# A change to a kernel

A Trainium2 kernel in Tile for eight cores. Each change is traced through the code before it is run; then its result is given, and at the end why.

## The inputs

From the reference program:

~~~python
D_MODEL = 1024
BATCH = 1
SEQ = 128
DEPTH = 1
DEC_BATCH = 1
DEC_SEQ = 512
PAST_LEN = 128
GRID_W = 64
N_HEADS = 8
QK_NOPE = 64
QK_ROPE = 32
V_HEAD = 64
Q_LORA = 256
KV_LORA = 128
ROPE_AXIS = QK_ROPE // 2
ROPE_BASE = 10000.0
ATTN_SCALE = (QK_NOPE + QK_ROPE) ** -0.5
Q_BLOCK = 128
D_CONV = D_MODEL
CONV_W = 3
N_GROUPS = 4
EXP_PER_GROUP = 8
N_EXPERTS = N_GROUPS * EXP_PER_GROUP
TOP_K = 2
D_EXPERT = 256
EPS = 1e-6
IN_COLS = 3 * D_CONV + Q_LORA + KV_LORA + QK_ROPE + 2 * D_MODEL
kernel_name = "hybrid_dit_conv_mla_hmoe_step"
_drawn_inputs = setup_float32
def setup_float32(seed: int = 0) -> dict:
    key = jax.random.key(0)
    ks = jax.random.split(key, 32)
    f32 = jnp.float32
    def nrm(k, shape, scale):
        return jax.random.normal(k, shape, f32) * scale
    def gain(k, shape):
        return 1.0 + 0.05 * jax.random.normal(k, shape, f32)
    L = DEPTH
    return {
        'x_prompt': nrm(ks[0], (BATCH, SEQ, D_MODEL), 1.0),
        'x_sample': nrm(ks[1], (DEC_BATCH, DEC_SEQ, D_MODEL), 1.0),
        'cache_ckv': nrm(ks[2], (DEC_BATCH, DEPTH, PAST_LEN, KV_LORA), 1.0),
        'cache_krope': nrm(ks[3], (DEC_BATCH, DEPTH, PAST_LEN, QK_ROPE), 1.0),
        'c': nrm(ks[4], (DEC_BATCH, D_MODEL), 1.0),
        'c_ctx': nrm(ks[5], (D_MODEL,), 1.0),
        'norm1': gain(ks[6], (L, D_MODEL)),
        'w_ada': nrm(ks[7], (L, D_MODEL, 6 * D_MODEL), D_MODEL ** -0.5),
        'b_ada': nrm(ks[8], (L, 6 * D_MODEL), 0.02),
        'w_in': nrm(ks[9], (L, D_MODEL, IN_COLS), D_MODEL ** -0.5),
        'conv_w': nrm(ks[10], (L, CONV_W, D_CONV), CONV_W ** -0.5),
        'w_conv_out': nrm(ks[11], (L, D_CONV, D_MODEL), D_CONV ** -0.5),
        'q_norm': gain(ks[12], (L, Q_LORA)),
        'w_uq': nrm(ks[13], (L, Q_LORA, N_HEADS * (QK_NOPE + QK_ROPE)), Q_LORA ** -0.5),
        'kv_norm': gain(ks[14], (L, KV_LORA)),
        'w_ukv': nrm(ks[15], (L, KV_LORA, N_HEADS * (QK_NOPE + V_HEAD)), KV_LORA ** -0.5),
        'w_o': nrm(ks[16], (L, N_HEADS * V_HEAD, D_MODEL), (N_HEADS * V_HEAD) ** -0.5),
        'w_mix_out': nrm(ks[17], (L, D_MODEL, D_MODEL), D_MODEL ** -0.5),
        'norm2': gain(ks[18], (L, D_MODEL)),
        'w_grp': nrm(ks[19], (L, D_MODEL, N_GROUPS), D_MODEL ** -0.5),
        'w_exp': nrm(ks[20], (L, D_MODEL, N_EXPERTS), D_MODEL ** -0.5),
        'w_up': nrm(ks[21], (L, N_EXPERTS, D_MODEL, D_EXPERT), D_MODEL ** -0.5),
        'w_gate': nrm(ks[22], (L, N_EXPERTS, D_MODEL, D_EXPERT), D_MODEL ** -0.5),
        'w_down': nrm(ks[23], (L, N_EXPERTS, D_EXPERT, D_MODEL), D_EXPERT ** -0.5),
        'final_norm': gain(ks[24], (D_MODEL,)),
    }
def setup_float32(seed=0):
    import zlib
    import numpy as np
    out = dict(_drawn_inputs(seed))
    spreads = {}
    factors = {'cache_ckv': 3.464, 'cache_krope': 5.759, 'q_norm': 8.0}
    for name, (base, spread) in spreads.items():
        noise = np.random.default_rng([zlib.crc32(name.encode()), seed]).standard_normal(out[name].shape)
        drawn = base * np.exp(spread * noise) if base else spread * noise
        out[name] = __import__('jax').numpy.asarray(drawn.astype(out[name].dtype))
    for name, factor in factors.items():
        out[name] = (out[name] * factor).astype(out[name].dtype)
    return out
def setup_inputs():
    return {k: jnp.asarray(v).astype(jnp.bfloat16) for k, v in setup_float32(0).items()}
~~~

## The kernel

This version passes the check below. Parts that the changes do not touch are left out, as marked.

~~~python
from types import SimpleNamespace
import numpy as np
from concourse import mybir
import concourse.bass as bass
from concourse.kernels.custom_comms.mesh import tile_mesh_einops_device
from concourse.masks import make_identity
BF = mybir.dt.bfloat16
F32 = mybir.dt.float32
ACT = mybir.ActivationFunctionType
ALU = mybir.AluOpType
AX = mybir.AxisListType
G8 = [list(range(8))]
MESH = ("core_a", "core_b", "hbm")
EPS = 1e-6
SCALE = 96.0 ** -0.5
def input_shard_spec():
    return {
        "w_conv_out": (None, None, MESH),
        "w_o": (None, None, MESH),
        "w_uq": (None, None, MESH),
        "w_ukv": (None, None, MESH),
    }
def _tables():
    inv = 1.0 / (10000.0 ** (np.arange(0, 16, 2, dtype=np.float32) / 16.0))
    pos = np.arange(512)
    ang = np.stack([(pos // 64)[:, None] * inv, (pos % 64)[:, None] * inv], 1).astype(np.float32)
    cos = np.repeat(np.cos(ang)[:, :, None, :], 2, axis=2).reshape(512, 32)
    sin = np.repeat(np.sin(ang)[:, :, None, :], 2, axis=2).reshape(512, 32)
    own = np.zeros((8, 80, 64), np.float32)
    own[:, :16, :32] = 1.0
    own[:, 16:, :32] = cos.reshape(8, 64, 32)
    own[:, 16:, 32:] = (sin * np.tile(np.repeat([-1.0, 1.0], 8), 2)).reshape(8, 64, 32)
    qt = np.zeros((64, 640), np.float32)
    qt[:32, :512] = cos.T
    qt[32:, :512] = sin.T
    qt[:32, 512:] = 1.0
    moe = np.zeros((128, 160), np.float32)
    moe[:80, 0:80] = np.triu(np.ones((80, 80)), 1)
    ids = np.arange(80)[:, None] * 8 + np.arange(8)
    moe[:80, 80:88] = ids
    moe[:80, 88:96] = ids - 1024.0
    moe[:, 97] = 1024.0
    moe[:, 98:102] = 8.0 ** np.arange(4)
    moe[:, 102:106] = np.arange(4) * 0.125
    moe[:, 106:110] = np.arange(4)
    moe[:, 112:144] = np.arange(32)
    return own.reshape(640, 64), qt, moe
def kernel(tc, ins, outs):
    nc = tc.nc
    I32, U32, F16 = mybir.dt.int32, mybir.dt.uint32, mybir.dt.float16
# ... lines 51 to 54 left out
    hd = nc.dram_tensor("h2_rows", [80, 8, 1024], BF)
    yd = nc.dram_tensor("y_rows", [640, 1024], BF)
    class InOrder:
        def __init__(self, engine):
            self.engine, self.last = engine, None
        def __getattr__(self, name):
            fn = getattr(self.engine, name)
            def call(*a, **kw):
                one = fn(*a, **kw)
                if InOrder.on:
                    if self.last is not None:
                        tc.add_manual_dep(one.ins, self.last.ins.name, mybir.DependencyInfo(mybir.DependencyClass.NoSync, mybir.DependencyReason.DATA), reason="program order")
                    self.last = one
                return one
            return call
    InOrder.on = True
    V, A, P, T, Y = (InOrder(e) for e in (nc.vector, nc.scalar, nc.gpsimd, nc.tensor, nc.sync))
    def mesh(out, in_, fence=False, **kw):
        tile_mesh_einops_device(tc, out, in_, replica_groups=G8, **kw)
        if fence:
            one = next(i for i in reversed(nc.cur_bb.bb.instructions) if "RemoteDMA" in type(i).__name__)
            P.last = SimpleNamespace(ins=one)
    with tc.sbuf_pool(name="sb", bufs=1) as sb, tc.psum_pool(name="ps", bufs=1) as pp:
        def S(shape, dt=BF, name=None, **kw):
            return sb.tile(shape, dt, name=name, **kw)
        def PB(name, dt=F32):
            return pp.tile([128, 1024], dt, name=name, tag="b2", bufs=3)
        def PS(name, dt=F32):
            return pp.tile([128, 512], dt, name=name, tag="b1", bufs=2)
        hist = []
        gate = [None]
        def load(dst, src, depth=3):
            d = Y.dma_start(dst, src)
            if gate[0] is not None:
                tc.add_manual_dep(d.ins, gate[0].ins.name, mybir.DependencyInfo(mybir.DependencyClass.Sync, mybir.DependencyReason.DATA), reason="behind an exchange")
                gate[0] = None
            if len(hist) >= depth:
                tc.add_manual_dep(d.ins, hist[-depth].ins.name, mybir.DependencyInfo(mybir.DependencyClass.Sync, mybir.DependencyReason.DATA), reason="pace")
            hist.append(d)
            return d
# ... lines 95 to 99 left out
        idb = S([128, 128], name="idb")
        make_identity(nc, idb[:])
        idf = S([128, 128], F32, name="idf")
        V.tensor_copy(idf[:], idb[:])
        pid = nc.sync.partition_id()
# ... lines 105 to 109 left out
        A.activation(tdum[:], mh[:], ACT.Tanh)
        def warm(n, big=False):
            pw = PB("pw") if big else PS("pw")
            for i in range(n):
                T.matmul(pw[:, 0:128], lhsT=ones[:], rhs=ones[:], start=True, stop=True)
        vr = S([56, 128], name="vr")
        vr2 = S([22, 128], name="vr2")
        for nm, lo, hi in (("norm2", 0, 8), ("final_norm", 8, 16), ("q_norm", 16, 18), ("kv_norm", 18, 19)):
# ... lines 118 to 120 left out
        win = ins["w_in"][0].rearrange("(k p) n -> p k n", p=128)
# ... lines 122 to 128 left out
        wl = S([128, 8, 416], name="wl", tag="X6")
        load(wl[:, 0:4], win[:, 0:4, 3072:3488], 4)
        Y.dma_start(vr2[19:22, :], ins["conv_w"][0, :, bass.ds(pid * 128, 128)])
        def rsqrt(y, ms):
            return P.tensor_tensor(y, ms, mh[0:y.shape[0], 0:y.shape[1]], ALU.pow)
        def modpart(w, nm, tag, **kw):
            ps = PS(tag)
            for m in range(nm):
                for k in range(8):
                    T.matmul(ps[:, 4 * m:4 * m + 4], lhsT=w[:, k, m * 128:(m + 1) * 128], rhs=scT[:, k, :], start=(k == 0), stop=(k == 7))
            snd = S([128, nm * 4], F32, name=tag + "s")
            gate[0] = V.tensor_copy(snd[:], ps[:, 0:nm * 4])
            rcv = S([128, 8, nm * 4], F32, name=tag + "r")
            mesh(rcv[:], snd[:], repeat="R p f -> S p R f", **kw)
            return rcv
        def modsum(rcv, n, bias, name):
            t = S([128, n, 2], F32, name=name)
            r4 = rcv[:].rearrange("p r (j c) -> p (r j) c", c=4)
            V.tensor_tensor(t[:], r4[:, :, 0:2], r4[:, :, 2:4], ALU.add)
            V.tensor_tensor(t[:], t[:], bias.unsqueeze(2).broadcast_to([128, n, 2]), ALU.add)
            return t
        warm(28)
        pc = PS("pc", BF)
        T.transpose(pc[:, 0:16], cr[:], idb[0:16, 0:16])
        th = S([128, 16], F32, name="th")
        A.activation(th[:], pc[:, 0:16], ACT.Tanh, scale=0.5)
        sc32 = S([128, 16], F32, name="sc32")
        V.scalar_tensor_tensor(sc32[:], th[:], 1.0, pc[:, 0:16], ALU.add, ALU.mult)
        scT = S([128, 8, 4], name="scT")
        scv = sc32[:].rearrange("p (c k) -> p c k", c=2)
        schi = scT[:, :, 0:2].rearrange("p k c -> p c k")
        V.tensor_scalar(schi, scv, 0.5, None, ALU.mult)
        V.scalar_tensor_tensor(scT[:, :, 2:4].rearrange("p k c -> p c k"), scv, 0.5, schi, ALU.mult, ALU.subtract)
        m1 = modpart(wa1, 2, "m1")
        load(wl[:, 4:8], win[:, 4:8, 3072:3488], 4)
        rown = S([80, 64], F32, name="rown")
        Y.dma_start(rown[:], d_own[bass.ds(pid * 80, 80), :])
        wcv = S([128, 3, 8, 128], name="wcv", tag="X7")
        wuq = S([128, 2, 128], name="wuq")
        load(wuq[:, :, 0:96], ins["w_uq"][0].rearrange("(k p) n -> p k n", p=128))
        wukv = S([128, 128], name="wukv")
        load(wukv[:], ins["w_ukv"][0])
        for i in (1, 2):
            for hf in range(2):
                load(wcv[:, i, 4 * hf:4 * hf + 4], win[:, 4 * hf:4 * hf + 4, bass.ds(pid * 128 + i * 1024, 128)])
        junk = S([128, 512], F32, name="junk")
        so = S([80, 2], F32, name="so")
        A.activation(junk[0:80, :], xo[:, 0:512], ACT.Square, scale=1.0 / 32, accum_out=so[:, 0:1])
        junk2 = S([80, 512], name="junk2", tag="tz")
        V.scalar_tensor_tensor(junk2[:], xo[:, 512:1024], 1.0 / 1024, xo[:, 512:1024], ALU.mult, ALU.mult, accum_out=so[:, 1:2])
        ro = S([80, 2], F32, name="ro")
        V.scalar_tensor_tensor(so[:, 0:1], so[:, 0:1], EPS, so[:, 1:2], ALU.add, ALU.add)
        rsqrt(ro[:, 0:1], so[:, 0:1])
        pv = PS("pv", BF)
        T.transpose(pv[:, 0:56], vr[:], idb[0:56, 0:56])
        vT = S([128, 80], F32, name="vT")
        V.tensor_copy(vT[:, 0:56], pv[:, 0:56])
        dro = S([80, 2, 80], name="dro")
        V.tensor_scalar(dro[:, 0], idb[0:80, 0:80], ro[:, 0:1], None, ALU.mult)
        V.scalar_tensor_tensor(dro[:, 1], idb[0:80, 0:80], ro[:, 0:1], dro[:, 0], ALU.mult, ALU.subtract)
        pxo = PB("pxo")
        for k in range(8):
            o = (k // 4) * 512 + (k % 4) * 80
            for i in range(2):
                T.matmul(pxo[:, o:o + 80], lhsT=xo[:, k * 128:(k + 1) * 128], rhs=dro[:, i], start=(i == 0), stop=(i == 1))
        pv2 = PS("pv2", BF)
        T.transpose(pv2[:, 0:22], vr2[:], idb[0:22, 0:22])
        warm(18)
        mod1 = modsum(m1, 16, vT[:, 0:16], "mod1")
        a1 = S([128, 8, 2], F32, name="a1")
        V.scalar_tensor_tensor(a1[:], mod1[:, 8:16, :], 1.0, vT[:, 48:56].unsqueeze(2).broadcast_to([128, 8, 2]), ALU.add, ALU.mult)
        def pyv(ps):
            return ps[:].rearrange("p (b f) -> p b f", b=2)[:, :, 0:320].rearrange("p b (k t) -> p b k t", k=4)
        hoT = S([128, 8, 80], name="hoT")
        hoL = S([128, 8, 80], name="hoL", tag="tz")
        ho32 = S([128, 8, 80], F32, name="ho32", tag="f3")
        for b in range(2):
            ks = slice(4 * b, 4 * b + 4)
            for c, lo, hi in ((0, 16, 80), (1, 0, 16)):
                V.tensor_tensor(ho32[:, ks, lo:hi], pyv(pxo)[:, b, :, lo:hi], a1[:, ks, c:c + 1].broadcast_to([128, 4, hi - lo]), ALU.mult)
            for c, lo, hi in ((0, 16, 80), (1, 0, 16)):
                gate[0] = (V if b else P).tensor_tensor(hoT[:, ks, lo:hi], ho32[:, ks, lo:hi], mod1[:, ks, c:c + 1].broadcast_to([128, 4, hi - lo]), ALU.add)
        hT = S([128, 8, 8, 80], name="hT", tag="X2")
        mesh(hT[:].rearrange("p r k t -> p r (k t)"), hoT[:].rearrange("p k t -> p (k t)"), fence=True, repeat="R p f -> S p R f")
        V.tensor_tensor(ho32[:], ho32[:], hoT[:], ALU.subtract)
        for c, lo, hi in ((0, 16, 80), (1, 0, 16)):
            V.tensor_tensor(hoL[:, :, lo:hi], ho32[:, :, lo:hi], mod1[:, 0:8, c:c + 1].broadcast_to([128, 8, hi - lo]), ALU.add)
        V.tensor_copy(vT[:, 56:78], pv2[:, 0:22])
        cch = S([128, 256], name="cch")
        P.memset(cch[:, 128:192], 0.0)
        Y.dma_start(cch[:, 0:128], ins["cache_ckv"][0, 0])
        for i in range(2):
            Y.dma_start(cch[:, 192 + 32 * i:224 + 32 * i], ins["cache_krope"][0, 0])
        for hf in range(2):
            load(wcv[:, 0, 4 * hf:4 * hf + 4], win[:, 4 * hf:4 * hf + 4, bass.ds(pid * 128, 128)])
        mc = S([128, 160], F32, name="mc")
        Y.dma_start(mc[:], d_moe[:, :])
        zz = S([128, 1024], name="zz", tag="f4")
        V.memset(zz[:], 0.0)
        lat = S([80, 512], F32, name="lat", tag="tlat")
        P.memset(lat[:, 384:448], 0.0)
        lgain = S([128, 4], F32, name="lgain")
        V.memset(lgain[:, 3:4], 1.0)
        V.tensor_copy(lgain[:, 0:3], vT[:, 72:75])
        pl = PS("pl")
        for i, src in enumerate((hoT, hoL)):
            for k in range(8):
                T.matmul(pl[0:80, 0:416], lhsT=src[:, k, :], rhs=wl[:, k, :], start=(i + k == 0), stop=(i + k == 8))
        sl = S([80, 2], F32, name="sl")
        A.activation(junk[0:80, 0:256], pl[0:80, 0:256], ACT.Square, scale=1.0 / 16, accum_out=sl[:, 0:1])
        A.activation(junk[0:80, 256:384], pl[0:80, 256:384], ACT.Square, scale=128.0 ** -0.5, accum_out=sl[:, 1:2])
        rl = S([80, 2], F32, name="rl")
        V.tensor_scalar(sl[:], sl[:], EPS, None, ALU.add)
        rsqrt(rl[:], sl[:])
        halves = lambda v: v.rearrange("p (a h j) -> p a h j", a=2, h=2)
        kt1 = S([80, 32], F32, name="kt1")
        kt2 = S([80, 32], F32, name="kt2")
        V.tensor_tensor(kt1[:], pl[0:80, 384:416], rown[:, 0:32], ALU.mult)
        for h in range(2):
            V.tensor_tensor(halves(kt2[:])[:, :, h], halves(pl[0:80, 384:416])[:, :, 1 - h], halves(rown[:, 32:64])[:, :, h], ALU.mult)
        V.tensor_tensor(lat[:, 448:512].rearrange("p (a d) -> p a d", a=2), kt1[:].unsqueeze(1).broadcast_to([80, 2, 32]), kt2[:].unsqueeze(1).broadcast_to([80, 2, 32]), ALU.add)
        V.tensor_scalar(lat[:, 0:256], pl[0:80, 0:256], rl[:, 0:1], None, ALU.mult)
        V.tensor_scalar(lat[:, 256:384], pl[0:80, 256:384], rl[:, 1:2], None, ALU.mult)
        def proj(w, name, ps=None, ks=range(8)):
            ps = PB(name) if ps is None else ps
            for k in ks:
                T.matmul(ps[:, 0:512], lhsT=w[:, k, :], rhs=hT[:, :, k, 16:80], start=(k == 0), stop=(k == 7))
                T.matmul(ps[:, 512:640], lhsT=w[:, k, :], rhs=hT[:, :, k, 0:16], start=(k == 0), stop=(k == 7))
            return ps
        warm(28)
        pcg = proj(wcv[:, 1], "pcg", None, range(2))
        plt = PS("plt")
        for b in range(4):
            T.transpose(plt[:, b * 80:(b + 1) * 80], lat[:, b * 128:(b + 1) * 128], idf[0:80, 0:80])
        latT = S([128, 4, 80], name="latT")
        gate[0] = V.tensor_tensor(latT[:], plt[:, 0:320].rearrange("p (b t) -> p b t", b=4), lgain[:].unsqueeze(2).broadcast_to([128, 4, 80]), ALU.mult)
        la = S([128, 8, 4, 80], name="la")
        mesh(la[:].rearrange("p r b t -> p r (b t)"), latT[:].rearrange("p b t -> p (b t)"), fence=True, repeat="R p f -> S p R f")
        rq = S([128, 640], F32, name="rq")
        load(rq[64:128, :], d_q[:, :])
        wr = S([128, 8, 36], name="wr")
        Y.dma_start(wr[:, :, 0:4], ins["w_grp"][0].rearrange("(k p) n -> p k n", p=128))
        Y.dma_start(wr[:, :, 4:36], ins["w_exp"][0].rearrange("(k p) n -> p k n", p=128))
        wg = S([128, 2, 8, 128], name="wg", tag="X8")
        for i in range(2):
            for hf in range(2):
                load(wg[:, i, 4 * hf:4 * hf + 4], win[:, 4 * hf:4 * hf + 4, bass.ds(pid * 128 + 3488 + i * 1024, 128)])
        wa2 = S([128, 8, 512], name="wa2", tag="X5")
        for i in range(4):
            load(wa2[:, 2 * i:2 * i + 2, :], wad[:, 2 * i:2 * i + 2, bass.ds(pid * 512 + 2048, 512)])
        wco = S([128, 8, 128], name="wco")
        load(wco[:], ins["w_conv_out"][0].rearrange("(k p) n -> p k n", p=128))
        wo = S([64, 8, 128], name="wo")
        load(wo[:], ins["w_o"][0].rearrange("(h p) n -> p h n", p=64))
        wmx = S([128, 8, 1024], name="wmx", tag="X4")
        wmv = ins["w_mix_out"][0].rearrange("(k p) n -> p k n", p=128)
# ... lines 285 to 288 left out
        def load_expert(g):
            for i, nm in enumerate(("w_gate", "w_up")):
                src = ins[nm][0, bass.ds(pid + g * 8, 1)].rearrange("o (k p) f -> (o p) k f", p=128)
                for hf in range(2):
                    load(wgu[:, g, i, 4 * hf:4 * hf + 4], src[:, 4 * hf:4 * hf + 4], 3 if g < 2 else 2)
            src = ins["w_down"][0, bass.ds(pid + g * 8, 1)].rearrange("o (k p) d -> (o p) k d", p=128)
            for f in range(2):
                load(wdn[:, g, f], src[:, f], 3 if g < 2 else 2)
        for g in range(2):
            load_expert(g)
        for i in range(5):
            load(yd[i * 128:(i + 1) * 128, :], zz[:], 2)
        U = S([128, 644], F32, name="U", tag="f1")
        for lo, hi in ((0, 1), (513, 515), (643, 644)):
            P.memset(U[:, lo:hi], 0.0)
        pct = PS("pct", BF)
        for b in range(2):
            T.transpose(pct[:, b * 128:(b + 1) * 128], cch[:, b * 128:(b + 1) * 128], idb[:])
        cT = S([128, 768], name="cT")
        A.activation(cT[:, 512:640], pct[:, 0:128], ACT.Copy)
        qa = S([128, 640], name="qa")
        ka = S([128, 768], name="ka")
        kw = [A.activation(ka[64:128, 512:640], pct[64:128, 128:256], ACT.Copy)]
        proj(wcv[:, 1], "pcg", pcg, range(2, 8))
        cg = S([128, 640], name="cg", tag="tcg")
        A.activation(cg[:], pcg[:, 0:640], ACT.Copy)
        pu = proj(wcv[:, 2], "pu", None, range(4))
        qsw = wuq[:, :, 96:128].rearrange("p k (a h j) -> p k a h j", a=2, h=2)
        qrw = wuq[:, :, 64:96].rearrange("p k (a h j) -> p k a h j", a=2, h=2)
        for a in range(2):
            P.tensor_scalar(qsw[:, :, a, 0, :], qrw[:, :, a, 1, :], -1.0, None, ALU.mult)
            P.tensor_copy(qsw[:, :, a, 1, :], qrw[:, :, a, 0, :])
        pk = PB("pk")
        T.matmul(pk[0:64, 0:512], lhsT=wukv[:, 0:64], rhs=la[:, :, 2, 16:80], start=True, stop=True)
        T.matmul(pk[0:64, 512:640], lhsT=wukv[:, 0:64], rhs=cT[:, 512:640], start=True, stop=True)
        T.matmul(pk[0:64, 640:768], lhsT=wukv[:, 0:64], rhs=la[:, :, 2, 0:16], start=True, stop=True)
        pq = PB("pq")
        for kk in range(2):
            T.matmul(pq[:, 0:512], lhsT=wuq[:, kk, :], rhs=la[:, :, kk, 16:80], start=(kk == 0), stop=(kk == 1))
            T.matmul(pq[:, 512:640], lhsT=wuq[:, kk, :], rhs=la[:, :, kk, 0:16], start=(kk == 0), stop=(kk == 1))
        kw.append(A.activation(ka[0:64, :], pk[0:64, 0:768], ACT.Copy))
        kv = [V.tensor_copy(ka[64:128, 0:512].rearrange("p (r t) -> p r t", r=8), la[64:128, :, 3, 16:80])]
        kv.append(V.tensor_copy(ka[64:128, 640:768].rearrange("p (r t) -> p r t", r=8), la[64:128, :, 3, 0:16]))
        for a in kv:
            for b in kw:
                tc.declare_no_dep(a.ins, b.ins, reason="other rows of the keys")
        qv = V.tensor_tensor(qa[64:128, :], pq[64:128, 0:640], rq[64:128, :], ALU.mult)
        proj(wcv[:, 2], "pu", pu, range(4, 8))
        qw = A.activation(qa[0:64, :], pq[0:64, 0:640], ACT.Copy)
        tc.declare_no_dep(qw.ins, qv.ins, reason="other rows of the queries")
        P.tensor_copy(cT[:, 0:512].rearrange("p (r t) -> p r t", r=8), la[:, :, 2, 16:80])
        P.tensor_copy(cT[:, 640:768].rearrange("p (r t) -> p r t", r=8), la[:, :, 2, 0:16])
        V.tensor_tensor(U[:, 1:513], pu[:, 0:512], cg[:, 0:512], ALU.mult)
        V.tensor_tensor(U[:, 515:643], pu[:, 512:640], cg[:, 512:640], ALU.mult)
        cv = S([128, 644], F32, name="cv", tag="f2")
        A.activation(cv[:, 1:643], U[:, 1:643], ACT.Copy, scale=vT[:, 76:77])
        oT = S([64, 640], name="oT")
        st = {}
        def s0(j):
            nk, k0 = (640, 0) if j < 4 else (128, 640)
            qs = slice(j * 128, (j + 1) * 128)
            pS = PB("pS")
            T.matmul(pS[:, 0:min(nk, 512)], lhsT=qa[:, qs], rhs=ka[:, k0:k0 + min(nk, 512)], start=True, stop=True)
            if nk > 512:
                T.matmul(pS[:, 512:640], lhsT=qa[:, qs], rhs=ka[:, 512:640], start=True, stop=True)
            mx = S([128, 4], F32, name="mx%d" % j)
            V.tensor_reduce(mx[:, 0:1], pS[:, 0:nk], AX.X, ALU.max)
            V.tensor_scalar(mx[:, 1:2], mx[:, 0:1], -SCALE, None, ALU.mult)
            pn = S([128, 640], name="pn", tag="pn", bufs=2)
            A.activation(pn[:, 0:nk], pS[:, 0:nk], ACT.Exp, scale=SCALE, bias=mx[:, 1:2], accum_out=mx[:, 2:3])
            st[j] = (nk, k0, mx, pn)
        def s1(j):
            nk, k0, mx, pn = st[j]
            pt = pp.tile([128, 1024], BF, name="pt", tag="b1", bufs=2)
            for b in range(nk // 128):
                T.transpose(pt[:, b * 128:(b + 1) * 128], pn[:, b * 128:(b + 1) * 128], idb[:])
            pT = S([128, 640], name="pT", tag="pT", bufs=2)
            if j % 2:
                A.activation(pT[:, 0:nk], pt[:, 0:nk], ACT.Copy)
            else:
                V.tensor_copy(pT[:, 0:nk], pt[:, 0:nk])
            st[j] = (nk, k0, mx, pT)
        def s2(j):
            nk, k0, mx, pT = st[j]
            po = PS("po")
            for b in range(nk // 128):
                T.matmul(po[:, 0:64], lhsT=pT[:, b * 128:(b + 1) * 128], rhs=va[:, k0 // 128 + b, :], start=(b == 0), stop=(b == nk // 128 - 1))
            on = S([128, 64], name="on", tag="on", bufs=2)
            V.reciprocal(mx[:, 3:4], mx[:, 2:3])
            V.tensor_scalar(on[:], po[:, 0:64], mx[:, 3:4], None, ALU.mult)
            st[j] = on
        def s3(j):
            pot = PS("pot", BF)
            T.transpose(pot[0:64, 0:128], st[j][:], idb[:])
            V.tensor_copy(oT[:, j * 128:(j + 1) * 128], pot[0:64, 0:128])
        def z_out(pbg):
            z = S([128, 640], name="z", tag="tz")
            V.tensor_tensor(z[:, 0:512], pbg[:, 0:512], cv[:, 1:513], ALU.mult)
            V.tensor_tensor(z[:, 512:640], pbg[:, 512:640], cv[:, 515:643], ALU.mult)
            za = S([128, 8, 640], name="za", tag="X1")
            mesh(za[:], z[:], fence=True, repeat="R p f -> S p R f")
            return za
        tg = S([128, 2, 640], F32, name="tg", tag="X7")
        def gate_out(i, ps):
            A.activation(tg[:, i, :], ps[:, 0:640], ACT.Tanh, scale=0.5)
        pf = {}
        def fill(w, name, q):
            if q == 0:
                pf[name] = PB(name)
            proj(w, name, pf[name], range(2 * q, 2 * q + 2))
        def fb(q):
            fill(wcv[:, 0], "pbg", q)
        def fg(i, q):
            fill(wg[:, i], "pg%d" % i, q)
            if q == 3:
                gate_out(i, pf["pg%d" % i])
        s0(0)
        s0(1)
        pvv = PS("pvv")
        for j in range(6):
            T.matmul(pvv[:, j * 64:(j + 1) * 64], lhsT=cT[:, j * 128:(j + 1) * 128], rhs=wukv[:, 64:128], start=True, stop=True)
        va = S([128, 6, 64], name="va")
        A.activation(va[:], pvv[:, 0:384].rearrange("p (j d) -> p j d", j=6), ACT.Copy)
        def tap(i):
            V.scalar_tensor_tensor(cv[:, 1:643], U[:, i:642 + i], vT[:, 75 + i:76 + i], cv[:, 1:643], ALU.mult, ALU.add)
        tap(0)
        fb(0)
        fb(1)
        s1(0)
        s0(2)
        tap(2)
        fb(2)
        s1(1)
        s2(0)
        s0(3)
        fb(3)
        s1(2)
        s2(1)
        s3(0)
        s0(4)
        za = z_out(pf["pbg"])
        s1(3)
        fg(0, 0)
        s2(2)
        s3(1)
        fg(0, 1)
        fg(0, 2)
        s1(4)
        s2(3)
        s3(2)
        fg(0, 3)
        m2 = modpart(wa2, 4, "m2", stream="side")
        gate[0] = None
        s2(4)
        s3(3)
        fg(1, 0)
        s3(4)
        oa = S([64, 8, 640], name="oa", tag="X3")
        mesh(oa[:], oT[:], fence=True, repeat="R p f -> S p R f")
        mod2 = modsum(m2, 32, vT[:, 16:48], "mod2")
        a2 = S([128, 8, 2], F32, name="a2")
        V.scalar_tensor_tensor(a2[:], mod2[:, 16:24, :], 1.0, vT[:, 56:64].unsqueeze(2).broadcast_to([128, 8, 2]), ALU.add, ALU.mult)
        def expand(src, mul, name):
            t = S([128, 8, 80], F32, name=name)
            for c, lo, hi in ((1, 0, 16), (0, 16, 80)):
                A.activation(t[:, :, lo:hi], src[:, :, c:c + 1].broadcast_to([128, 8, hi - lo]), ACT.Copy, scale=mul)
            return t
        g1e = expand(mod2[:, 0:8, :], 0.5, "g1e")
        s2e = expand(mod2[:, 8:16, :], 1.0, "s2e")
        a2e = expand(a2[:], 1.0, "a2e")
        g2e = expand(mod2[:, 24:32, :], 1.0, "g2e")
        for q in range(1, 4):
            fg(1, q)
        pyc = PB("pyc")
        for k in range(8):
            T.matmul(pyc[:, 0:512], lhsT=wco[:, k, :], rhs=za[:, k, 0:512], start=(k == 0), stop=(k == 7))
            T.matmul(pyc[:, 512:640], lhsT=wco[:, k, :], rhs=za[:, k, 512:640], start=(k == 0), stop=(k == 7))
        yc = S([128, 640], F32, name="yc", tag="f1")
        V.scalar_tensor_tensor(yc[:], tg[:, 0, :], 1.0, pyc[:, 0:640], ALU.add, ALU.mult)
        def natural(src, dst, nm):
            pn_ = PB(nm)
            for k in range(8):
                T.transpose(pn_[0:80, k * 128:(k + 1) * 128], src[:, k, :], idf[:])
            A.activation(dst, pn_[0:80, :], ACT.Copy)
        pxr = PB("pxr", BF)
        for k in range(8):
            T.transpose(pxr[:, k * 80:(k + 1) * 80], xo[:, k * 128:(k + 1) * 128], idb[0:80, 0:80])
        xoT = S([128, 8, 80], name="xoT")
        A.activation(xoT[:].rearrange("p k t -> p (k t)"), pxr[:, 0:640], ACT.Copy)
        ym = S([128, 640], F32, name="ym", tag="f2")
        mg = S([128, 8, 80], name="mg", tag="tlat")
# ... lines 480 to 553 left out
        CA = S([80, 12, 4], F32, name="CA")
# ... lines 555 to 594 left out
        CB = S([80, 12, 4], F32, name="CB")
        CC = S([80, 12, 4], F32, name="CC")
# ... lines 597 to 613 left out
        qs = S([80, 5, 8], F16, name="qs")
# ... lines 615 to 621 left out
        def index(c, j, q):
            V.tensor_tensor(oh[:, c], iot[:, j * 128:(j + 1) * 128].unsqueeze(1).broadcast_to([80, 8, 128]), q.unsqueeze(2).broadcast_to([80, 8, 128]), ALU.is_equal)
            ps = PS("ppid")[:, 0:2]
            for r in range(8):
                T.matmul(ps, lhsT=oh[:, c, r, :], rhs=idw[:, r, :], start=(r == 0), stop=(r == 7))
            nm = "%d_%d" % (c, j)
            ix = S([128, 2], U32, name="ix" + nm)
            V.tensor_tensor(ix[:], ps[:, 0:2], mc[:, 96:98], ALU.add)
            gat = P.indirect_dma_start(hg[:, c, :], None, hrows, bass.IndirectOffsetOnAxis(ap=ix[:, 0:1], axis=0), bounds_check=639, oob_is_err=False)
            return ix, gat
        def a1_rows(c):
            b = c % 4
            pt = pp.tile([128, 1024], BF, name="pt", tag="b1", bufs=2)
            for k in range(8):
                T.transpose(pt[:, k * 128:(k + 1) * 128], hg[:, c, k * 128:(k + 1) * 128], idb[:])
            V.tensor_copy(hgT[:, b, 0:512], pt[:, 0:512])
            A.activation(hgT[:, b, 512:1024], pt[:, 512:1024], ACT.Copy)
        def a2_up(c, wgu_k):
            b = c % 4
            pgu = PB("pgu")
            for k in range(8):
                T.matmul(pgu[:, 0:512], lhsT=hgT[:, b, k * 128:(k + 1) * 128], rhs=wgu_k(k), start=(k == 0), stop=(k == 7))
            eth = S([128, 256], F32, name="eth", tag="eth", bufs=2)
            A.activation(eth[:], pgu[:, 0:256], ACT.Tanh, scale=0.5)
            V.scalar_tensor_tensor(eth[:], eth[:], 1.0, pgu[:, 0:256], ALU.add, ALU.mult)
            ea = S([128, 256], name="ea", tag="ea", bufs=2)
            V.scalar_tensor_tensor(ea[:], eth[:], 0.5, pgu[:, 256:512], ALU.mult, ALU.mult)
            return ea
        def b1_mid(ea):
            pa = PS("pa", BF)
            for f in range(2):
                T.transpose(pa[:, f * 128:(f + 1) * 128], ea[:, f * 128:(f + 1) * 128], idb[:])
            eT = S([128, 256], name="eT", tag="eT", bufs=2)
            V.tensor_copy(eT[:], pa[:, 0:256])
            return eT
# ... lines 657 to 672 left out
        def wg_of(g):
            return lambda k: wgu[:, g, :, k, :]
        def wd_of(g):
            return lambda f, hf: wdn[:, g, f, hf * 512:(hf + 1) * 512]
# ... lines 677 to 679 left out
        def over_capacity():
            V.scalar_tensor_tensor(fl[:, 3], fl[:, 1], -128.0, pcnt[:], ALU.mult, ALU.add)
            V.tensor_scalar(fl[:, 4], fl[:, 3], 128.5, None, ALU.is_gt)
            for j in (2, 3, 4):
                V.scalar_tensor_tensor(fl[:, 4], fl[:, 3], 128.0 * j + 0.5, fl[:, 4], ALU.is_gt, ALU.add)
            V.tensor_tensor(fl[:, 2], fl[:, 4], mc[:, 98:102], ALU.mult)
            V.tensor_reduce(fs[:, 2:3], fl[:, 2], AX.X, ALU.add)
            V.tensor_copy(xi[:, 1:2], fs[0:1, 2:3])
            V.scalar_tensor_tensor(qo[:], fl[0:80, 1].unsqueeze(2).broadcast_to([80, 4, 8]), -128.0, qs[:, 0:4], ALU.mult, ALU.add)
# ... lines 689 to 693 left out
        gate[0] = idx[0][1]
# ... lines 695 to 730 left out
        code = nc.values_load(xi[0:1, 1:2], min_val=0, max_val=4096)
        InOrder.on = False
# ... lines 733 to 739 left out
        InOrder.on = True
        V.last = A.last = P.last = T.last = Y.last = None
# ... lines 742 to 745 left out
        s3 = S([80, 8], F32, name="s3")
# ... lines 747 to 772 left out
~~~

## The check

Each version is built for the chip and then run in the instruction-level simulator with its race detector on. The run must end, and the outputs must be finite and agree with the reference within bounds. A version can fail by a data race, a semaphore race, a deadlock, NaN or inf, wrong values, a read of memory that it has not written, or a refusal by the build. The simulator fills memory that was never written with NaN and refuses most reads of bytes that still belong to an earlier tile. Tile gives a tile its slot at its first write; tiles of one tag take their slots in the order in which the code first writes them, while other ready work may be reordered; a deadlock over slots is found when the kernel is built. The race detector takes semaphore waits and drains, with what follows from them, as order. Queue order serves between TensorE's matmuls and transposes, except in the row-tile case below; on another engine it does not order a compute instruction's write after an earlier compute instruction's read, whatever the distance. It also counts as data races, when nothing orders them, two engines on one PSUM bank and 32-partition quadrant, reads included; two matmuls from different row tiles of one tiling mode into one bank and quadrant; and two Pool instructions in which different Q7 cores both read or both write the same 16 partitions, the cores being counted from each operand's start partition. A wait on an engine's compute instruction covers its earlier compute instructions. Most reads of SBUF or PSUM bytes last written under another tensor's name are refused, padding included.

## Change 1, to the kernel above

~~~diff
--- before.py
+++ after.py
@@ -44,7 +44,7 @@
     moe[:, 102:106] = np.arange(4) * 0.125
     moe[:, 106:110] = np.arange(4)
     moe[:, 112:144] = np.arange(32)
-    return own.reshape(640, 64), qt, moe
+    return own.reshape(640, 64), qt * np.float32(SCALE), moe
 def kernel(tc, ins, outs):
     nc = tc.nc
     I32, U32, F16 = mybir.dt.int32, mybir.dt.uint32, mybir.dt.float16
@@ -159,6 +159,7 @@
         schi = scT[:, :, 0:2].rearrange("p k c -> p c k")
         V.tensor_scalar(schi, scv, 0.5, None, ALU.mult)
         V.scalar_tensor_tensor(scT[:, :, 2:4].rearrange("p k c -> p c k"), scv, 0.5, schi, ALU.mult, ALU.subtract)
+        warm(7)
         m1 = modpart(wa1, 2, "m1")
         load(wl[:, 4:8], win[:, 4:8, 3072:3488], 4)
         rown = S([80, 64], F32, name="rown")
@@ -168,9 +169,10 @@
         load(wuq[:, :, 0:96], ins["w_uq"][0].rearrange("(k p) n -> p k n", p=128))
         wukv = S([128, 128], name="wukv")
         load(wukv[:], ins["w_ukv"][0])
-        for i in (1, 2):
+        def load_conv(i):
             for hf in range(2):
                 load(wcv[:, i, 4 * hf:4 * hf + 4], win[:, 4 * hf:4 * hf + 4, bass.ds(pid * 128 + i * 1024, 128)])
+        load_conv(1)
         junk = S([128, 512], F32, name="junk")
         so = S([80, 2], F32, name="so")
         A.activation(junk[0:80, :], xo[:, 0:512], ACT.Square, scale=1.0 / 32, accum_out=so[:, 0:1])
@@ -181,6 +183,7 @@
         rsqrt(ro[:, 0:1], so[:, 0:1])
         pv = PS("pv", BF)
         T.transpose(pv[:, 0:56], vr[:], idb[0:56, 0:56])
+        warm(16)
         vT = S([128, 80], F32, name="vT")
         V.tensor_copy(vT[:, 0:56], pv[:, 0:56])
         dro = S([80, 2, 80], name="dro")
@@ -193,7 +196,7 @@
                 T.matmul(pxo[:, o:o + 80], lhsT=xo[:, k * 128:(k + 1) * 128], rhs=dro[:, i], start=(i == 0), stop=(i == 1))
         pv2 = PS("pv2", BF)
         T.transpose(pv2[:, 0:22], vr2[:], idb[0:22, 0:22])
-        warm(18)
+        warm(26)
         mod1 = modsum(m1, 16, vT[:, 0:16], "mod1")
         a1 = S([128, 8, 2], F32, name="a1")
         V.scalar_tensor_tensor(a1[:], mod1[:, 8:16, :], 1.0, vT[:, 48:56].unsqueeze(2).broadcast_to([128, 8, 2]), ALU.add, ALU.mult)
@@ -210,17 +213,19 @@
                 gate[0] = (V if b else P).tensor_tensor(hoT[:, ks, lo:hi], ho32[:, ks, lo:hi], mod1[:, ks, c:c + 1].broadcast_to([128, 4, hi - lo]), ALU.add)
         hT = S([128, 8, 8, 80], name="hT", tag="X2")
         mesh(hT[:].rearrange("p r k t -> p r (k t)"), hoT[:].rearrange("p k t -> p (k t)"), fence=True, repeat="R p f -> S p R f")
-        V.tensor_tensor(ho32[:], ho32[:], hoT[:], ALU.subtract)
-        for c, lo, hi in ((0, 16, 80), (1, 0, 16)):
-            V.tensor_tensor(hoL[:, :, lo:hi], ho32[:, :, lo:hi], mod1[:, 0:8, c:c + 1].broadcast_to([128, 8, hi - lo]), ALU.add)
+        for b, E in ((1, V), (0, P)):
+            ks = slice(4 * b, 4 * b + 4)
+            E.tensor_tensor(ho32[:, ks], ho32[:, ks], hoT[:, ks], ALU.subtract)
+            for c, lo, hi in ((0, 16, 80), (1, 0, 16)):
+                E.tensor_tensor(hoL[:, ks, lo:hi], ho32[:, ks, lo:hi], mod1[:, ks, c:c + 1].broadcast_to([128, 4, hi - lo]), ALU.add)
         V.tensor_copy(vT[:, 56:78], pv2[:, 0:22])
         cch = S([128, 256], name="cch")
         P.memset(cch[:, 128:192], 0.0)
         Y.dma_start(cch[:, 0:128], ins["cache_ckv"][0, 0])
         for i in range(2):
             Y.dma_start(cch[:, 192 + 32 * i:224 + 32 * i], ins["cache_krope"][0, 0])
-        for hf in range(2):
-            load(wcv[:, 0, 4 * hf:4 * hf + 4], win[:, 4 * hf:4 * hf + 4, bass.ds(pid * 128, 128)])
+        load_conv(2)
+        load_conv(0)
         mc = S([128, 160], F32, name="mc")
         Y.dma_start(mc[:], d_moe[:, :])
         zz = S([128, 1024], name="zz", tag="f4")
@@ -231,35 +236,39 @@
         V.memset(lgain[:, 3:4], 1.0)
         V.tensor_copy(lgain[:, 0:3], vT[:, 72:75])
         pl = PS("pl")
-        for i, src in enumerate((hoT, hoL)):
-            for k in range(8):
-                T.matmul(pl[0:80, 0:416], lhsT=src[:, k, :], rhs=wl[:, k, :], start=(i + k == 0), stop=(i + k == 8))
+        for i, (src, k) in enumerate([(hoT, k) for k in range(8)] + [(hoL, k) for k in (4, 5, 6, 7, 0, 1, 2, 3)]):
+            T.matmul(pl[0:80, 0:416], lhsT=src[:, k, :], rhs=wl[:, k, :], start=(i == 0), stop=(i == 15))
         sl = S([80, 2], F32, name="sl")
-        A.activation(junk[0:80, 0:256], pl[0:80, 0:256], ACT.Square, scale=1.0 / 16, accum_out=sl[:, 0:1])
-        A.activation(junk[0:80, 256:384], pl[0:80, 256:384], ACT.Square, scale=128.0 ** -0.5, accum_out=sl[:, 1:2])
+        sqa = [A.activation(junk[0:80, 0:256], pl[0:80, 0:256], ACT.Square, scale=1.0 / 16, accum_out=sl[:, 0:1]),
+               A.activation(junk[0:80, 256:384], pl[0:80, 256:384], ACT.Square, scale=128.0 ** -0.5, accum_out=sl[:, 1:2])]
+        lcp = [V.tensor_copy(lat[:, 0:384], pl[0:80, 0:384])]
         rl = S([80, 2], F32, name="rl")
         V.tensor_scalar(sl[:], sl[:], EPS, None, ALU.add)
         rsqrt(rl[:], sl[:])
         halves = lambda v: v.rearrange("p (a h j) -> p a h j", a=2, h=2)
         kt1 = S([80, 32], F32, name="kt1")
         kt2 = S([80, 32], F32, name="kt2")
-        V.tensor_tensor(kt1[:], pl[0:80, 384:416], rown[:, 0:32], ALU.mult)
+        lcp.append(V.tensor_tensor(kt1[:], pl[0:80, 384:416], rown[:, 0:32], ALU.mult))
         for h in range(2):
-            V.tensor_tensor(halves(kt2[:])[:, :, h], halves(pl[0:80, 384:416])[:, :, 1 - h], halves(rown[:, 32:64])[:, :, h], ALU.mult)
+            lcp.append(V.tensor_tensor(halves(kt2[:])[:, :, h], halves(pl[0:80, 384:416])[:, :, 1 - h], halves(rown[:, 32:64])[:, :, h], ALU.mult))
+        for a in lcp:
+            for b in sqa:
+                tc.declare_no_dep(a.ins, b.ins, reason="both only read the sums")
         V.tensor_tensor(lat[:, 448:512].rearrange("p (a d) -> p a d", a=2), kt1[:].unsqueeze(1).broadcast_to([80, 2, 32]), kt2[:].unsqueeze(1).broadcast_to([80, 2, 32]), ALU.add)
-        V.tensor_scalar(lat[:, 0:256], pl[0:80, 0:256], rl[:, 0:1], None, ALU.mult)
-        V.tensor_scalar(lat[:, 256:384], pl[0:80, 256:384], rl[:, 1:2], None, ALU.mult)
+        drl = S([80, 2, 80], F32, name="drl")
+        for i in range(2):
+            V.tensor_scalar(drl[:, i], idf[0:80, 0:80], rl[:, i:i + 1], None, ALU.mult)
         def proj(w, name, ps=None, ks=range(8)):
             ps = PB(name) if ps is None else ps
             for k in ks:
                 T.matmul(ps[:, 0:512], lhsT=w[:, k, :], rhs=hT[:, :, k, 16:80], start=(k == 0), stop=(k == 7))
                 T.matmul(ps[:, 512:640], lhsT=w[:, k, :], rhs=hT[:, :, k, 0:16], start=(k == 0), stop=(k == 7))
             return ps
-        warm(28)
-        pcg = proj(wcv[:, 1], "pcg", None, range(2))
+        warm(24)
+        pcg = proj(wcv[:, 1], "pcg", None, range(3))
         plt = PS("plt")
-        for b in range(4):
-            T.transpose(plt[:, b * 80:(b + 1) * 80], lat[:, b * 128:(b + 1) * 128], idf[0:80, 0:80])
+        for b in (3, 0, 1, 2):
+            T.matmul(plt[:, b * 80:(b + 1) * 80], lhsT=lat[:, b * 128:(b + 1) * 128], rhs=idf[0:80, 0:80] if b == 3 else drl[:, b // 2], start=True, stop=True)
         latT = S([128, 4, 80], name="latT")
         gate[0] = V.tensor_tensor(latT[:], plt[:, 0:320].rearrange("p (b t) -> p b t", b=4), lgain[:].unsqueeze(2).broadcast_to([128, 4, 80]), ALU.mult)
         la = S([128, 8, 4, 80], name="la")
@@ -306,18 +315,19 @@
             T.transpose(pct[:, b * 128:(b + 1) * 128], cch[:, b * 128:(b + 1) * 128], idb[:])
         cT = S([128, 768], name="cT")
         A.activation(cT[:, 512:640], pct[:, 0:128], ACT.Copy)
-        qa = S([128, 640], name="qa")
         ka = S([128, 768], name="ka")
         kw = [A.activation(ka[64:128, 512:640], pct[64:128, 128:256], ACT.Copy)]
-        proj(wcv[:, 1], "pcg", pcg, range(2, 8))
+        proj(wcv[:, 1], "pcg", pcg, range(3, 8))
         cg = S([128, 640], name="cg", tag="tcg")
         A.activation(cg[:], pcg[:, 0:640], ACT.Copy)
-        pu = proj(wcv[:, 2], "pu", None, range(4))
+        pu = proj(wcv[:, 2], "pu")
         qsw = wuq[:, :, 96:128].rearrange("p k (a h j) -> p k a h j", a=2, h=2)
         qrw = wuq[:, :, 64:96].rearrange("p k (a h j) -> p k a h j", a=2, h=2)
         for a in range(2):
             P.tensor_scalar(qsw[:, :, a, 0, :], qrw[:, :, a, 1, :], -1.0, None, ALU.mult)
             P.tensor_copy(qsw[:, :, a, 1, :], qrw[:, :, a, 0, :])
+        V.tensor_tensor(U[:, 1:513], pu[:, 0:512], cg[:, 0:512], ALU.mult)
+        V.tensor_tensor(U[:, 515:643], pu[:, 512:640], cg[:, 512:640], ALU.mult)
         pk = PB("pk")
         T.matmul(pk[0:64, 0:512], lhsT=wukv[:, 0:64], rhs=la[:, :, 2, 16:80], start=True, stop=True)
         T.matmul(pk[0:64, 512:640], lhsT=wukv[:, 0:64], rhs=cT[:, 512:640], start=True, stop=True)
@@ -332,65 +342,53 @@
         for a in kv:
             for b in kw:
                 tc.declare_no_dep(a.ins, b.ins, reason="other rows of the keys")
-        qv = V.tensor_tensor(qa[64:128, :], pq[64:128, 0:640], rq[64:128, :], ALU.mult)
-        proj(wcv[:, 2], "pu", pu, range(4, 8))
-        qw = A.activation(qa[0:64, :], pq[0:64, 0:640], ACT.Copy)
-        tc.declare_no_dep(qw.ins, qv.ins, reason="other rows of the queries")
+        qa = [S([128, 128], name="qa0"), S([128, 512], name="qa1")]
+        for i, c in enumerate((slice(0, 128), slice(128, 640))):
+            qv = V.tensor_tensor(qa[i][64:128, :], pq[64:128, c], rq[64:128, c], ALU.mult)
+            qw = A.activation(qa[i][0:64, :], pq[0:64, c], ACT.Copy, scale=SCALE)
+            tc.declare_no_dep(qw.ins, qv.ins, reason="other rows of the queries")
         P.tensor_copy(cT[:, 0:512].rearrange("p (r t) -> p r t", r=8), la[:, :, 2, 16:80])
         P.tensor_copy(cT[:, 640:768].rearrange("p (r t) -> p r t", r=8), la[:, :, 2, 0:16])
-        V.tensor_tensor(U[:, 1:513], pu[:, 0:512], cg[:, 0:512], ALU.mult)
-        V.tensor_tensor(U[:, 515:643], pu[:, 512:640], cg[:, 512:640], ALU.mult)
         cv = S([128, 644], F32, name="cv", tag="f2")
-        A.activation(cv[:, 1:643], U[:, 1:643], ACT.Copy, scale=vT[:, 76:77])
+        P.tensor_scalar(cv[:, 1:643], U[:, 1:643], vT[:, 76:77], None, ALU.mult)
         oT = S([64, 640], name="oT")
-        st = {}
-        def s0(j):
-            nk, k0 = (640, 0) if j < 4 else (128, 640)
-            qs = slice(j * 128, (j + 1) * 128)
-            pS = PB("pS")
-            T.matmul(pS[:, 0:min(nk, 512)], lhsT=qa[:, qs], rhs=ka[:, k0:k0 + min(nk, 512)], start=True, stop=True)
-            if nk > 512:
-                T.matmul(pS[:, 512:640], lhsT=qa[:, qs], rhs=ka[:, 512:640], start=True, stop=True)
-            mx = S([128, 4], F32, name="mx%d" % j)
-            V.tensor_reduce(mx[:, 0:1], pS[:, 0:nk], AX.X, ALU.max)
-            V.tensor_scalar(mx[:, 1:2], mx[:, 0:1], -SCALE, None, ALU.mult)
-            pn = S([128, 640], name="pn", tag="pn", bufs=2)
-            A.activation(pn[:, 0:nk], pS[:, 0:nk], ACT.Exp, scale=SCALE, bias=mx[:, 1:2], accum_out=mx[:, 2:3])
-            st[j] = (nk, k0, mx, pn)
-        def s1(j):
-            nk, k0, mx, pn = st[j]
+        st = [SimpleNamespace(nk=640 if j < 4 else 128, k0=0 if j < 4 else 640) for j in range(5)]
+        def scores(j):
+            o = st[j]
+            q = qa[0][:] if j == 0 else qa[1][:, (j - 1) * 128:j * 128]
+            o.ps = PB("pS")
+            T.matmul(o.ps[:, 0:min(o.nk, 512)], lhsT=q, rhs=ka[:, o.k0:o.k0 + min(o.nk, 512)], start=True, stop=True)
+            if o.nk > 512:
+                T.matmul(o.ps[:, 512:640], lhsT=q, rhs=ka[:, 512:640], start=True, stop=True)
+        def expo(j):
+            o = st[j]
+            o.mx = S([128, 3], F32, name="mx%d" % j)
+            V.tensor_reduce(o.mx[:, 0:1], o.ps[:, 0:o.nk], AX.X, ALU.max, negate=True)
+            o.pn = S([128, 640], name="pn", tag="pn", bufs=2)
+            A.activation(o.pn[:, 0:o.nk], o.ps[:, 0:o.nk], ACT.Exp, bias=o.mx[:, 0:1], accum_out=o.mx[:, 1:2])
+        def probs(j):
+            o = st[j]
             pt = pp.tile([128, 1024], BF, name="pt", tag="b1", bufs=2)
-            for b in range(nk // 128):
-                T.transpose(pt[:, b * 128:(b + 1) * 128], pn[:, b * 128:(b + 1) * 128], idb[:])
-            pT = S([128, 640], name="pT", tag="pT", bufs=2)
-            if j % 2:
-                A.activation(pT[:, 0:nk], pt[:, 0:nk], ACT.Copy)
-            else:
-                V.tensor_copy(pT[:, 0:nk], pt[:, 0:nk])
-            st[j] = (nk, k0, mx, pT)
-        def s2(j):
-            nk, k0, mx, pT = st[j]
+            for b in range(o.nk // 128):
+                T.transpose(pt[:, b * 128:(b + 1) * 128], o.pn[:, b * 128:(b + 1) * 128], idb[:])
+            o.pT = S([128, 640], name="pT", tag="pT", bufs=2)
+            V.tensor_copy(o.pT[:, 0:o.nk], pt[:, 0:o.nk])
+            V.reciprocal(o.mx[:, 2:3], o.mx[:, 1:2])
+        def values(j):
+            o = st[j]
             po = PS("po")
-            for b in range(nk // 128):
-                T.matmul(po[:, 0:64], lhsT=pT[:, b * 128:(b + 1) * 128], rhs=va[:, k0 // 128 + b, :], start=(b == 0), stop=(b == nk // 128 - 1))
-            on = S([128, 64], name="on", tag="on", bufs=2)
-            V.reciprocal(mx[:, 3:4], mx[:, 2:3])
-            V.tensor_scalar(on[:], po[:, 0:64], mx[:, 3:4], None, ALU.mult)
-            st[j] = on
-        def s3(j):
+            n = o.nk // 128
+            for b in range(n):
+                T.matmul(po[:, 0:64], lhsT=o.pT[:, b * 128:(b + 1) * 128], rhs=va[:, o.k0 // 128 + b, :], start=(b == 0), stop=(b == n - 1))
+            o.on = S([128, 64], name="on", tag="on", bufs=2)
+            V.tensor_scalar(o.on[:], po[:, 0:64], o.mx[:, 2:3], None, ALU.mult)
+        def back(j):
             pot = PS("pot", BF)
-            T.transpose(pot[0:64, 0:128], st[j][:], idb[:])
+            T.transpose(pot[0:64, 0:128], st[j].on[:], idb[:])
             V.tensor_copy(oT[:, j * 128:(j + 1) * 128], pot[0:64, 0:128])
-        def z_out(pbg):
-            z = S([128, 640], name="z", tag="tz")
-            V.tensor_tensor(z[:, 0:512], pbg[:, 0:512], cv[:, 1:513], ALU.mult)
-            V.tensor_tensor(z[:, 512:640], pbg[:, 512:640], cv[:, 515:643], ALU.mult)
-            za = S([128, 8, 640], name="za", tag="X1")
-            mesh(za[:], z[:], fence=True, repeat="R p f -> S p R f")
-            return za
+        def tap(i):
+            V.scalar_tensor_tensor(cv[:, 1:643], U[:, i:642 + i], vT[:, 75 + i:76 + i], cv[:, 1:643], ALU.mult, ALU.add)
         tg = S([128, 2, 640], F32, name="tg", tag="X7")
-        def gate_out(i, ps):
-            A.activation(tg[:, i, :], ps[:, 0:640], ACT.Tanh, scale=0.5)
         pf = {}
         def fill(w, name, q):
             if q == 0:
@@ -401,50 +399,60 @@
         def fg(i, q):
             fill(wg[:, i], "pg%d" % i, q)
             if q == 3:
-                gate_out(i, pf["pg%d" % i])
-        s0(0)
-        s0(1)
+                A.activation(tg[:, i, :], pf["pg%d" % i][:, 0:640], ACT.Tanh, scale=0.5)
+        scores(0)
+        scores(1)
         pvv = PS("pvv")
         for j in range(6):
             T.matmul(pvv[:, j * 64:(j + 1) * 64], lhsT=cT[:, j * 128:(j + 1) * 128], rhs=wukv[:, 64:128], start=True, stop=True)
         va = S([128, 6, 64], name="va")
         A.activation(va[:], pvv[:, 0:384].rearrange("p (j d) -> p j d", j=6), ACT.Copy)
-        def tap(i):
-            V.scalar_tensor_tensor(cv[:, 1:643], U[:, i:642 + i], vT[:, 75 + i:76 + i], cv[:, 1:643], ALU.mult, ALU.add)
+        expo(0)
+        expo(1)
         tap(0)
         fb(0)
         fb(1)
-        s1(0)
-        s0(2)
+        fb(2)
+        scores(2)
+        probs(0)
+        fb(3)
+        bg = S([128, 640], F32, name="bg", tag="f3")
+        A.activation(bg[:], pf["pbg"][:, 0:640], ACT.Copy)
+        expo(2)
         tap(2)
-        fb(2)
-        s1(1)
-        s2(0)
-        s0(3)
-        fb(3)
-        s1(2)
-        s2(1)
-        s3(0)
-        s0(4)
-        za = z_out(pf["pbg"])
-        s1(3)
+        z = S([128, 640], name="z", tag="tz")
+        P.tensor_tensor(z[:, 0:512], bg[:, 0:512], cv[:, 1:513], ALU.mult)
+        P.tensor_tensor(z[:, 512:640], bg[:, 512:640], cv[:, 515:643], ALU.mult)
+        za = S([128, 8, 640], name="za", tag="X1")
+        mesh(za[:], z[:], fence=True, repeat="R p f -> S p R f", stream="side")
+        probs(1)
+        values(0)
+        scores(3)
+        expo(3)
+        m2 = modpart(wa2, 4, "m2", stream="m2")
+        gate[0] = None
+        back(0)
+        values(1)
+        probs(2)
+        scores(4)
+        expo(4)
         fg(0, 0)
-        s2(2)
-        s3(1)
+        back(1)
+        values(2)
+        probs(3)
         fg(0, 1)
+        back(2)
+        values(3)
+        probs(4)
         fg(0, 2)
-        s1(4)
-        s2(3)
-        s3(2)
+        back(3)
+        values(4)
         fg(0, 3)
-        m2 = modpart(wa2, 4, "m2", stream="side")
-        gate[0] = None
-        s2(4)
-        s3(3)
-        fg(1, 0)
-        s3(4)
+        back(4)
         oa = S([64, 8, 640], name="oa", tag="X3")
         mesh(oa[:], oT[:], fence=True, repeat="R p f -> S p R f")
+        for q in range(4):
+            fg(1, q)
         mod2 = modsum(m2, 32, vT[:, 16:48], "mod2")
         a2 = S([128, 8, 2], F32, name="a2")
         V.scalar_tensor_tensor(a2[:], mod2[:, 16:24, :], 1.0, vT[:, 56:64].unsqueeze(2).broadcast_to([128, 8, 2]), ALU.add, ALU.mult)
@@ -457,8 +465,6 @@
         s2e = expand(mod2[:, 8:16, :], 1.0, "s2e")
         a2e = expand(a2[:], 1.0, "a2e")
         g2e = expand(mod2[:, 24:32, :], 1.0, "g2e")
-        for q in range(1, 4):
-            fg(1, q)
         pyc = PB("pyc")
         for k in range(8):
             T.matmul(pyc[:, 0:512], lhsT=wco[:, k, :], rhs=za[:, k, 0:512], start=(k == 0), stop=(k == 7))
~~~

### Trace

1. The diff, in order.
- `_tables`: `qt` times SCALE, same shape.
- `warm(7)`, `warm(16)`, `warm(26)`, `warm(24)`: extra or resized dummy matmuls on tag b1.
- `load_conv`: the load of `wcv[:, 2]` moves behind the `hT` exchange.
- `hoL`: halves on V (k 4-7) and P (k 0-3).
- `pl`: one 16-matmul group, reordered.
- `sqa`, `lcp`: a raw copy of `pl[0:80, 0:384]` to `lat`, and `declare_no_dep` between the V and A readers of `pl`.
- `drl` [80,2,80] F32 and matmuls into `plt` replace scaling and transposes.
- `pcg` splits at 3; `pu` is unsplit; the `U` products move up.
- `qa` becomes `qa0`, `qa1`, scaled; `cv` starts on P.
- Attention becomes scores/expo/probs/values/back; `bg` (tag f3); `z` on P; mesh streams "side" and "m2".
- The `fg(1, q)` fills move ahead of `mod2`.

2. Scale. The rope rows become `pq * rq`, with `rq` loaded from the scaled table. The other rows take `scale=SCALE` in the Copy. So all 128 contraction rows of `qa` carry SCALE exactly once. Then `expo` uses no scale, with the bias being the negated maximum of the scaled scores (`negate=True`). The result is exp(s - max), as before. `mx` columns: 0 bias, 1 sum, 2 reciprocal; three columns suffice, and `probs(j)` writes column 2 before `values(j)` reads it.

3. b1 slots (2). The order is pc, pw(7), m1, pv, pw(16), pv2, pw(26), pl, pw(24), plt. `pc` is last read by the `scT` chain's `sc32`, emitted before `warm(7)`. pw(16) can need m1's slot, which is free after the `snd` copy, and that copy precedes the `vT` copy on V. pv2 can take pv's slot, freed by `V.tensor_copy(vT[:, 0:56], ...)`, emitted earlier. pl comes after the `pv2` read. plt takes the slot of pw(24) or of pl. No wait points forward.

4. b2 slots (3): pxo A, pcg B, pu C, pk A, pq B, pS0 C, pS1 A, pbg B, pS2 C, pS3 A, pS4 B, pg0 C, pg1 A, pyc B. Each reuse needs an earlier reader: pq needs `cg`, pS0 needs the `U` products (now emitted before pk), pS2 needs `expo(0)` (emitted before `scores(2)`), pS3 `expo(1)`, pS4 the copy to `bg`, pg0 `expo(2)`, pg1 `expo(3)`. All stand earlier in the text, so the in-order chains close without a cycle here.

5. `hoL`. P handles `ho32[:, 0:4]` and `hoT[:, 0:4]`, V the other half; the slices are disjoint, and all are SBUF, which Pool may touch. The `hoT` subtraction reads values already written by both engines, with Tile's dependencies. The `pl` group reads hoT 0..7, then hoL 4..7, 0..3: `start` at i = 0, `stop` at i = 15, sixteen products, the same sum as before.

6. `plt`. For b = 0, 1 the rhs is `drl[:, 0]`, for b = 2 `drl[:, 1]`, for b = 3 `idf`. lhsT is `lat` [80,128] and rhs [80,80], both F32; the result is the transpose with each token's column scaled by `rl`. Columns 384:448 come from `P.memset`, 448:512 from the rope sum, 0:384 from the new copy. Every column is written under `lat` before being read. Each of the four is a one-matmul group, so clearing has_written bits in between loses no data.

7. Who orders the two engines on `pl`? `PS("pl")` is one bank, partitions 0-79, quadrants 0 to 2. A reads it in
`A.activation(junk[0:80, 0:256], pl[0:80, 0:256], ACT.Square, ...)`
and again at columns 256:384. V reads it in
`lcp = [V.tensor_copy(lat[:, 0:384], pl[0:80, 0:384])]`.
Same bank, same quadrants, two engines. The Trainium skill's PSUM page states that ScalarE-read with VectorE-read on one bank and quadrant raises `PSUM_COLLISION`, and that colliding readers mostly return wrong data. The check counts reads too.

8. Does any edge remain? Tile would serialize same-bank pairs of two engines, but
`for a in lcp: for b in sqa: tc.declare_no_dep(a.ins, b.ins, ...)`
takes exactly that edge away for all pairs. The copy needs the last `pl` matmul and its V predecessors. Those predecessors are `lgain`, `zz`, `vT` and the hoL work; none waits on A's squares. The squares need the same matmul and earlier A work; none of that waits on the copy. The copy writes `lat` and the squares write `junk` and `sl`, so no other tile links them. V's `tensor_scalar(sl[:], ...)` does wait on both squares, but it stands after the copy in V's queue.

9. The remaining `lcp` members: `kt1` and both `kt2` products follow that `tensor_scalar(sl)` on V, which waits for A's squares; the wait orders them behind A. Only the `lat` copy is exposed. Both it and the first square are released by the same final matmul, so they also overlap in time.

10. Is the quadrant exception of help? For `qv`/`qw`, V reads `pq[64:128]` and A `pq[0:64]`: different quadrants, so that waiver is sound. For `pl` both start at partition 0, so the exception does not apply. The stated reason, "both only read the sums", does not meet the bank rule.

11. Remaining places. `bg` in tag f3 is 640 F32, equal to `ho32`, whose last reader is the hoL work, long before. `tg` in X7 is written at `fg(0, 3)`, after `fb(3)` read the last of `wcv`. `z` on P reads only `bg` and `cv`, both SBUF, as Pool requires; both are complete. `P.tensor_scalar` writes `cv[:, 1:643]`; column 0 and 643 are not read by the taps or by `z`. `fg(1, q)` before `mod2` uses `wg[:, 1]`, loaded earlier. What the helper does with a stream named "m2" is not printed, so no conclusion is drawn. Added SBUF is small (`drl` 640 bytes).

12. Weighing. Scale, slots, tile contents and group flags hold. The one fault is the unordered pair of `pl` reads by V and A on one bank and quadrants 0 to 2, with the only ordering edge waived. It holds on every schedule and comes early, before the latent exchange. The forecast is a data race reported at the `lat` copy against the Square activations; residual doubt rests on whether the waiver really drops the bank edge.

Verdict before the run: it fails with a data race (chance of passing: 7 in 100).

### Result

The version failed with a data race.

~~~text
concourse.bass_interp.WorkerRaceCondition: Worker process crashed during simulation: 1 (exit code 1), 3 (exit code 1), 6 (exit code 1), 8 (exit code 1)
Worker 1 raised bass_rust.PsumBankConflict: PSUM bank conflict (core 0): DVE READ(pl_345) and the earlier Activation READ(pl_345) both use PSUM bank 0, partitions 0-31, and nothing orders them: the earlier instruction is Activation instruction #6 and engine DVE is only synchronized with Activation instructions through #5. Two engines may not access one 2048-byte PSUM bank within the same 32-partition quadrant at the same time, reads included and whether or not their bytes overlap (here partitions 0-79 on Activation and 0-79 on DVE): the bank is one single-ported RAM per partition and the hardw [cut]
Prior Instruction I-363 : ACT Activation wait:S[PE_88]>=128 out=[dt.float32@junk_219_set:[[512, 80], [1, 256]], dt.float32@sl_362_set:[[2, 80], [1, 1]]] in=[dt.float32@pl_345_set:[[512, 80], [1, 256]], 0, 0.0625, 0] func=ActivationFunctionType.Square  layer=timed_kernel
Current Instruction I-365 : DVE TensorCopy wait:S[PE_88]>=128 out=[dt.float32@lat_340_set:[[512, 80], [1, 384]]] in=[dt.float32@pl_345_set:[[512, 80], [1, 384]]]  update:S[DVE_88]++1 layer=timed_kernel
Prior Instruction Traceback:
File "kernel.py", line 242, in kernel
sqa = [A.activation(junk[0:80, 0:256], pl[0:80, 0:256], ACT.Square, scale=1.0 / 16, accum_out=sl[:, 0:1]),
File "kernel.py", line 63, in call
one = fn(*a, **kw)
~~~

## Trying a fix

Steps 7 and 8 found this fault. I-363 is the first Square of `sqa` reading `pl_345`, I-365 the `lat` copy heading `lcp`; DVE has seen Activation only through #5, not #6. Dropping the `lcp`/`sqa` waiver restores the wait; step 10 clears the `pq` waiver.

~~~diff
--- before.py
+++ after.py
@@ -252,7 +252,4 @@
         for h in range(2):
             lcp.append(V.tensor_tensor(halves(kt2[:])[:, :, h], halves(pl[0:80, 384:416])[:, :, 1 - h], halves(rown[:, 32:64])[:, :, h], ALU.mult))
-        for a in lcp:
-            for b in sqa:
-                tc.declare_no_dep(a.ins, b.ins, reason="both only read the sums")
         V.tensor_tensor(lat[:, 448:512].rearrange("p (a d) -> p a d", a=2), kt1[:].unsqueeze(1).broadcast_to([80, 2, 32]), kt2[:].unsqueeze(1).broadcast_to([80, 2, 32]), ALU.add)
         drl = S([80, 2, 80], F32, name="drl")
~~~

Without the waiver, Tile's same-bank rule makes the `lat` copy wait for both Square activations, and the later `kt1` and `kt2` reads are covered as well. The squares wait for nothing after them on V, so no cycle arises, and no space is added. What remains is a fault that the early stop hid: the attention order, `z` on P, or the stream named "m2", whose helper is not printed. The slot counts argue against a deadlock, so passing is likelier than not. Chance of passing: 77 in 100.

The patched version passed the check.

The run confirms that, with the waiver gone, the check passes; it tested no part of change 1 alone, and the patched version was not run on a chip. The patch cures the fault: the `lat` copy and the squares are now ordered. It gives up their overlap on `pl`, and the rest of change 1 stays. The lists `sqa` and `lcp` remain, unused. The printed code shows no other place to mend.

## Why change 1 failed

The deciding rule is in the message and on the Trainium skill's PSUM page: two engines may not access one bank and 32-partition quadrant at once, reads included. Before the change, Tile's same-bank edge stood between V's and A's reads of `pl`, and V's reads also followed `V.tensor_scalar(sl[:], sl[:], EPS, None, ALU.add)`, which needs both squares. A chip would be harmed too: such a pair of reads raises `PSUM_COLLISION`, and colliding readers mostly get wrong data.

The trace in hindsight. The forecast was right; steps 7 and 8 decided it, and step 9 rightly left only the copy exposed. The result settles the doubt in step 12, whether "the waiver really drops the bank edge": it does.

Step 11 left the mesh stream "m2" undecided, since the helper is not printed; the patched version passed with that stream in place.

To carry over. When a change adds `declare_no_dep` between two engines' accesses to a PSUM tile, check whether they share a bank and a 32-partition quadrant. If they do, the waiver is safe only where another wait still orders them, as for `kt1` and `kt2` here; that both only read does not make it safe. Under the bank rule, accesses in different quadrants need no order.
